# A change to a kernel

A Trainium2 kernel in raw Bass. Each change is traced through the code before it is run; then its result is given, and at the end why.

## The inputs

From the reference program:

~~~python
D_MODEL = 1024
BATCH = 1
SEQ = 512
DEPTH = 2
GRID_W = 64
CTX_LEN = 256
ROPE_BASE = 10000.0
Q_BLOCK = 128
EPS = 1e-6
MLA_HEADS = D_MODEL // 128
MLA_NOPE = 64
MLA_ROPE = 32
MLA_QK = MLA_NOPE + MLA_ROPE
MLA_V = 64
Q_LORA = 3 * D_MODEL // 8
KV_LORA = D_MODEL // 4
MLA_IN = Q_LORA + KV_LORA + MLA_ROPE
CONV_CH = D_MODEL // 2
CONV_K = 31
EVEN_IN = MLA_IN + 2 * CONV_CH
EVEN_OUT = MLA_HEADS * MLA_V + CONV_CH
RW_N = 64
RW_HEADS = D_MODEL // 128
RW_DIM = RW_HEADS * RW_N
DECAY_LORA = 64
ICLR_LORA = 64
GATE_LORA = 128
SHIFT_K = 3
RW_IN = 3 * RW_DIM + 2 * DECAY_LORA + 2 * ICLR_LORA + GATE_LORA
GN_EPS = 64e-5
NA_HEADS = D_MODEL // 128
NA_DIM = 64
WIN_H = 8
WIN_W = 16
NA_IN = 3 * NA_HEADS * NA_DIM
ODD_IN = RW_IN + NA_IN
ODD_OUT = RW_DIM + NA_HEADS * NA_DIM
N_EXPERTS = 16
D_EXPERT = D_MODEL
EC_FACTOR = 2
N_HEADS = 16
HEAD_DIM = D_MODEL // N_HEADS
HD = N_HEADS * HEAD_DIM
ROT_DIM = HEAD_DIM // 4
ROPE_THETA = 500000.0
N_KV_GROUPS = 2
CMP_LEN = 32
def setup_inputs(seed=0):
    out = dict(first_inputs(seed))
    for name, value in second_inputs(seed + 1).items():
        if name != "x":
            out[name + "_2"] = value
    return out
def setup_inputs(seed=0):
    import zlib
    import numpy as np
    out = dict(_drawn_inputs(seed))
    spreads = {}
    factors = {'norm1_g': 3.21,
     'mla_q_norm': 8.0,
     'mla_kv_norm': 7.194,
     'mla_q_g': 8.0,
     'mla_k_g': 8.0,
     'cv_dw_b': 5.405,
     'cv_ln_g': 4.174,
     'cv_ln_b': 8.0,
     'rw_w2': 4.635,
     'rw_k_k': 4.117,
     'rw_k_a': 3.308,
     'rw_r_k': 2.944,
     'rw_gn_g': 5.622,
     'rw_gn_b': 8.0,
     'na_q_g': 8.0,
     'na_k_g': 8.0,
     'na_rpb': 6.93,
     'a_norm_2': 4.938,
     'a_b_f_2': 2.942,
     'a_q_gain_2': 8.0,
     'a_k_gain_2': 7.623,
     'kv_norm_2': 8.0,
     'kc_pe_2': 8.0,
     'vc_pe_2': 63.198,
     'kc_gain_2': 8.0,
     'ks_gain_2': 8.0,
     'kw_gain_2': 8.0,
     'b_norm_2': 8.0,
     'b_b_gate_2': 49.39,
     'b_q_gain_2': 8.0,
     'f_norm_2': 2.744,
     'f_conv_b_2': 5.716}
    for name, (base, spread) in spreads.items():
        noise = np.random.default_rng([zlib.crc32(name.encode()), seed]).standard_normal(out[name].shape)
        drawn = base * np.exp(spread * noise) if base else spread * noise
        out[name] = __import__('jax').numpy.asarray(drawn.astype(out[name].dtype))
    for name, factor in factors.items():
        out[name] = (out[name] * factor).astype(out[name].dtype)
    return out
~~~

## The kernel

This version passes the check below. Parts that the changes do not touch are left out, as marked.

~~~python
from collections import namedtuple
from contextlib import ExitStack
import concourse.bass as bass
import numpy as np
from concourse import mybir
F32 = mybir.dt.float32
F32R = mybir.dt.float32r
I32 = mybir.dt.int32
ALU = mybir.AluOpType
ACT = mybir.ActivationFunctionType
AX_X = mybir.AxisListType.X
P = 128
D = 1024
# ... lines 14 to 18 left out
NT = LT + CT
TOK = SEQ + CTX
# ... lines 21 to 75 left out
def modulation(nc, cT, padded, select4, ada_w, ada_b, modT, ident, first=(), rest=()):
    W, HK, NL, G = 512, 2, 8, 32
    NCH, STEPS = 2, KD // HK
    PER = D // W
    pieces = [(n, g) for n in range(NCH) for g in range(STEPS)]
    wv = ada_w.rearrange("(g k p) n -> g p k n", p=P, k=HK)
    with Stage(nc) as st:
# ... lines 83 to 101 left out
        turned = st.sem("mod_turned")
# ... lines 103 to 128 left out
        def _(pe):
# ... lines 130 to 144 left out
            for c, (n, g) in enumerate(pieces):
# ... lines 146 to 148 left out
                for k in range(HK):
                    for half in range(PER):
                        c0 = (PER * k + half) * G
# ... lines 152 to 189 left out
class Ahead:
    NAMES = ["landed0", "landed1", "landed2", "landed3", "bias_landed", "used", "sums_kept", "summed", "kept", "stored"]
    def __init__(self, nc, ctx, mods, groups, before, sums=None, per=4):
        self.nc, self.before, self.mods, self.per = nc, before, mods, per
# ... lines 194 to 199 left out
        self.b, self.rows = mods["b"], mods["rows"]
# ... lines 201 to 210 left out
    def load(self, eng, s):
        c, g = s // 4, s % 4
        layer, c0 = self.where[c]
# ... lines 214 to 219 left out
        for i, (layer, c0) in enumerate(self.groups):
# ... lines 221 to 227 left out
    def partial(self, pe, c, ps):
# ... lines 229 to 233 left out
        for g in range(4):
            pe.wait_ge(self.landed[g], 16 * (done + 1))
            for k in range(2):
                c0 = 32 * (g % 2 * 2 + k)
# ... lines 238 to 250 left out
    def keep_partial(self, act, c, ps):
# ... lines 252 to 255 left out
        self.nc.scalar.activation(self.part, ps[c % 2][:, :], ACT.Copy).then_inc(self.sums_kept, 1)
    def keep_total(self, act, c, ps):
        act.wait_ge(self.summed, self.before + c + 1)
        self.nc.scalar.activation(self.sums[self.slot(c), c % 4, :], ps[2 + c % 2][0:2, :], ACT.Copy).then_inc(self.kept, 1)
# ... lines 260 to 271 left out
    def store(self, sp, chunks):
        a, n = chunks[0], len(chunks)
        layer, c0 = self.where[a]
# ... lines 275 to 298 left out
        turned = st.sem("turned")
# ... lines 300 to 403 left out
def linear(nc, h, K, w, jobs, RING=3, whole=None, low_from=None, beside=(), mod=None, then=None, early=None, residual=None):
# ... lines 405 to 414 left out
    before = [sum(len(units(p)) for p in pieces[:c]) for c in range(len(pieces) + 1)]
    with Stage(nc) as st:
# ... lines 417 to 449 left out
        def _(pe):
            u = 0
            for c, piece in enumerate(pieces):
                job, a, b = piece
                pe.wait_ge(split, c + 1)
                for unit in units(piece):
                    if u >= NB:
                        pe.wait_ge(kept, u - NB + 1)
                    if job[0] == "tok":
# ... lines 459 to 462 left out
                        cols = slice(t * P, (t + 1) * P)
                    else:
                        f, (r0, r1) = unit
                        out = ps[u % NB][:, 0:r1 - r0]
                        cols = slice(r0, r1)
# ... lines 468 to 496 left out
        def _(dve):
# ... lines 498 to 505 left out
            for i, t in enumerate(whole_tiles):
                cols = slice(t * P, (t + 1) * P)
# ... lines 508 to 529 left out
def normed_linear(nc, x, segments, h, w, jobs, ident, heads=(), RING=3, beside=(), early=None, arrived=None, guest=None):
    hh, hl = h
    PW, NB, HK, HD = 256, 4, KD // 2, 64
# ... lines 533 to 546 left out
    before = [sum(len(units(p)) for p in pieces[:c]) for c in range(len(pieces) + 1)]
    with Stage(nc) as st:
# ... lines 549 to 554 left out
        wide = [P, max([z[1] for z in shapes], default=1), max([z[2] for z in shapes], default=1)]
# ... lines 556 to 565 left out
        normed, turned = st.sem("normed"), st.sem("turned")
# ... lines 567 to 605 left out
        def _(pe):
# ... lines 607 to 619 left out
            for c, piece in enumerate(pieces):
                job, a, b = piece
                pe.wait_ge(split, c + 1)
                for unit in units(piece):
                    if u >= NB:
                        pe.wait_ge(kept, u - NB + 1)
                    if job[0] == "tok":
# ... lines 627 to 630 left out
                        cols = slice(t * P, (t + 1) * P)
                    else:
# ... lines 633 to 635 left out
                        cols = slice(r0, r1)
# ... lines 637 to 651 left out
        def _(act):
# ... lines 653 to 670 left out
            def rows_hi_part(i):
                t = tiles[i]
                gain, shift = column[t]
                cols = slice(t * P, (t + 1) * P)
                for half in range(2):
                    ks = slice(half * HK, (half + 1) * HK)
                    if shift is not None:
                        act.wait_ge(moved, 2 * i + half + 1)
                        nc.scalar.activation(hh[:, ks, cols], part[:, half], ACT.Copy).then_inc(rows_hi, 1)
# ... lines 680 to 719 left out
        def _(dve):
# ... lines 721 to 735 left out
            def shifted_lo(j):
                ks, cols = slice(j % 2 * HK, (j % 2 + 1) * HK), slice(tiles[j // 2] * P, (tiles[j // 2] + 1) * P)
                dve.wait_ge(rows_hi, j + 1)
                tt(hl[:, ks, cols], part[:, j % 2], hh[:, ks, cols].bitcast(F32), ALU.subtract).then_inc(rows_split, 1)
            def rows_lo_part(i):
                t = tiles[i]
                gain, shift = column[t]
                cols = slice(t * P, (t + 1) * P)
# ... lines 744 to 791 left out
            def head_rope(c):
                if c in roped:
# ... lines 794 to 796 left out
                    for y in range(2):
                        ws, other = slice(y * 8, y * 8 + 8), slice(8 - y * 8, 16 - y * 8)
# ... lines 799 to 849 left out
def product_norm(nc, parts, w, x, early, bufs, gain, nT, ffn, side):
    (oh, ol), (hh, hl) = parts, nT
    wh, wl, xn, row = bufs
    HK, NL, NC = KD // 2, 2, 4
    wv = w.rearrange("(g k p) n -> g p k n", p=P, k=HK)
    chunks = [(c0, g) for c0 in (0, 512) for g in range(2)]
    with Stage(nc) as st:
# ... lines 857 to 862 left out
        summed, kept = st.sem("rows_summed"), st.sem("rows_kept")
        squared, total, root_ready = st.sem("squared"), st.sem("squares_added"), st.sem("root_ready")
        eps_ready, row_landed = st.sem("eps_ready"), st.sem("gain_landed")
        normed, turned = st.sem("rows_normed"), st.sem("halves_turned")
# ... lines 867 to 870 left out
        def _(sp):
            for c in range(NL, NC):
                c0, g = chunks[c]
                sp.wait_ge(split, HK + c - NL)
                sp.dma_start(land[:, c % NL, :, :], wv[g][:, :, c0:c0 + 512]).then_inc(landed[c % NL], 16)
# ... lines 876 to 915 left out
        def _(act):
# ... lines 917 to 935 left out
            for c in range(NC):
# ... lines 937 to 941 left out
                for k in range(HK if c == 0 else 0):
                    nc.scalar.activation(wh[:, 0, k, :], land[:, 0, k, :], ACT.Copy).then_inc(hi_ready, 1)
                if c:
                    nc.scalar.activation(wh[:, c % NL, :, :], land[:, c % NL, :, :], ACT.Copy).then_inc(hi_ready, 1)
            for t in range(LT):
                square(t, 0)
            for c in range(ffn.AHEAD):
                act.wait_ge(ffn.early.landed[c], 16)
                nc.scalar.activation(ffn.wh[:, c, :], ffn.early.land[:, c, :], ACT.Copy).then_inc(ffn_hi, 1)
# ... lines 951 to 1018 left out
def head_norm(nc, z, tiles, heads, dim, gain, pre=None, rope=None, scale=1.0, mod=None, pieces=()):
    n = len(tiles)
    with Stage(nc) as st:
# ... lines 1022 to 1060 left out
        def _(dve):
# ... lines 1062 to 1079 left out
            if rope:
                rtiles, c0, halves, w, cos, sin = rope
                W = halves * 2 * w
# ... lines 1083 to 1101 left out
def turn(nc, jobs, ident, split=False, rows=None, beside=(), early=None):
    with Stage(nc) as st:
        ps = [st.ps(f"turn_ps{i}", [P, 512]) for i in range(4)]
        turned = st.sem("turned")
# ... lines 1106 to 1110 left out
        def _(sp):
            if early is not None and rows is not None:
                early.load_first(sp)
            if rows is not None:
                sp.wait_ge(*rows)
# ... lines 1116 to 1134 left out
        def _(act):
            for u, (srcs, dst, _) in enumerate(jobs if split else ()):
                act.wait_ge(turned, u + 1)
                m, c = srcs[0].shape[1], sum(s.shape[0] for s in srcs)
                nc.scalar.activation(dst[0], ps[u % 4][0:m, 0:c], ACT.Copy).then_inc(hi_ready, 1)
# ... lines 1140 to 1152 left out
def turn_stacks(nc, jobs, ident, ahead=(), ahead_landed=None):
    with Stage(nc) as st:
# ... lines 1155 to 1157 left out
        turned = st.sem("turned")
# ... lines 1159 to 1184 left out
        def _(act):
            for u, (src, hi, _) in enumerate(jobs):
                act.wait_ge(turned, u + 1)
                nc.scalar.activation(hi, ps[u % 4][:, 0:src.shape[1] * P], ACT.Copy).then_inc(hi_ready, 1)
# ... lines 1189 to 1198 left out
def paired_attention(nc, groups, ident, early=None, spare=None, bias_landed=None, beside=None):
# ... lines 1200 to 1215 left out
    with Stage(nc) as st:
# ... lines 1217 to 1223 left out
        sm = st.sb("prob_sum", [P, SM])
# ... lines 1225 to 1234 left out
        turned = st.sem("probs_turned")
# ... lines 1236 to 1254 left out
        def _(pe):
# ... lines 1256 to 1270 left out
            def values(c):
# ... lines 1272 to 1283 left out
                for j in range(steps):
                    for y in range(2):
                        i = 2 * c + y
                        mm = nc.tensor.matmul(out[64 * y:64 * y + 64, 0:P], units[i][2][j], pT[:, i % ST, j * P:(j + 1) * P],
                                              start=(fresh and not opening and j == 0), stop=(last and j == steps - 1),
                                              skip_group_check=True)
# ... lines 1290 to 1303 left out
        def _(act):
            def copy(i):
                if i >= ST:
                    act.wait_ge(summed, (i - ST) // 2 + 1)
                for k in range(first[i], first[i + 1]):
                    _, a, b = chunks[k]
                    act.wait_ge(turned, k + 1)
                    nc.scalar.activation(pT[:, i % ST, a:b], pt[k % 2][:, 0:b - a], ACT.Copy).then_inc(tkept, 1)
# ... lines 1312 to 1463 left out
def conv_norm(nc, acc, outT, gain, bias, ident, copy, early):
    W = 4 * P
    with Stage(nc) as st:
# ... lines 1467 to 1470 left out
        rows = [st.ps(f"rows_ps{t}", [P, W]) for t in range(NT)]
        cols = [st.ps(f"columns_ps{i}", [P, 4, P]) for i in range(2)]
        moved = st.sem("rows_moved")
        turned = st.sem("rows_turned")
# ... lines 1475 to 1542 left out
class RowGains:
    def __init__(self, nc, ctx, d, i, rows, mod_dram):
        self.nc, self.rows = nc, rows
        self.shared = ctx.enter_context(nc.sbuf_tensor(f"gains_then_rows_{Stage.turn}", [P, 4, D], F32))
# ... lines 1547 to 1556 left out
def mixture(nc, d, i, x, nt, mod_dram, cst, gains, arrived, landed, loaded):
# ... lines 1558 to 1560 left out
    R = LR + CR
    NS = 2 if CR else 1
    rows_of = [0] * LT + [1] * (nt - LT)
    E = N_EXP
    HK, QK = KD // 2, KD // 4
    LW, CW = D // 2, D // 4
    W = LW + (CW if CR else 0)
# ... lines 1568 to 1579 left out
    with Stage(nc) as st:
# ... lines 1581 to 1587 left out
        rows, ys = [shared[0:R, c, :] for c in range(2)], [shared[:, 2 + c, 0:W] for c in range(2)]
# ... lines 1589 to 1610 left out
        py = st.ps("down_ps", [P, D])
# ... lines 1612 to 1637 left out
        before = list(loaded)
# ... lines 1639 to 1701 left out
        def _(pe):
# ... lines 1703 to 1751 left out
            def latent_part(out, v, g):
# ... lines 1753 to 1755 left out
                for kk in range(QK):
                    k = q * QK + kk
                    for n in range(2):
                        mm = nc.tensor.matmul(out[n * 64:(n + 1) * 64, 0:LW], v[:, k, 0:LR],
                                              land[c][:, kk, n * LW:(n + 1) * LW], start=(k == 0), stop=(k == KD - 1),
                                              skip_group_check=True)
                if not CR:
                    mm.then_inc(used, 1)
            def context_part(out, v, g):
                c = g % NL
                q = order[g][2]
                for kk in range(QK):
                    k = q * QK + kk
                    for n in range(4):
                        mm = nc.tensor.matmul(out[n * 32:(n + 1) * 32, LW:W], v[:, k, LR:R],
                                              land[c][:, kk, n * CW:(n + 1) * CW], start=(k == 0), stop=(k == KD - 1),
                                              skip_group_check=True, tile_position=(0, n * 32))
# ... lines 1773 to 1809 left out
        def _(act):
            def rows_kept(e):
                for half in range(2):
                    act.wait_ge(rows_turned, 2 * e + half + 1)
                    nc.scalar.activation(xs[:, half * HK:(half + 1) * HK, :],
                                         misc[half][:, 0:HK * R].rearrange("p (k r) -> p k r", k=HK),
                                         ACT.Copy).then_inc(xs_ready, 1)
# ... lines 1817 to 1828 left out
            def keep_scores(t):
                act.wait_ge(summed, t + 1)
                nc.scalar.activation(left[:, t * P:(t + 1) * P], scores(t), ACT.Copy).then_inc(scores_kept, 1)
# ... lines 1832 to 1834 left out
            for t in range(nt):
                for half in range(2):
                    act.wait_ge(n_turned, 2 * t + half + 1)
                    nc.scalar.activation(nT[:, half * HK:(half + 1) * HK, t * P:(t + 1) * P],
                                         (p3, py)[t % 2][:, half * 512:(half + 1) * 512]
                                         .rearrange("p (k r) -> p k r", k=HK), ACT.Copy).then_inc(n_kept, 1)
# ... lines 1841 to 1856 left out
        def _(dve):
            chain = Chain(dve, chained)
            tt = nc.vector.tensor_tensor
            wide = [P, nt, E]
# ... lines 1861 to 1888 left out
            tt(ex[:, :, :], pl, m[:, :].unsqueeze(2).broadcast_to(wide), ALU.subtract).then_inc(ready, 1)
# ... lines 1890 to 1892 left out
            tt(ex[:, :, :], ex[:, :, :], s[:, :].unsqueeze(2).broadcast_to(wide), ALU.mult).then_inc(soft, 1)
# ... lines 1894 to 1927 left out
QL, KVL, RD, DQ = 384, 256, 32, 96
CONV = 512
def even_layer(nc, d, x, modT, gates, cst, mod_dram, ahead, next_loads):
    ident = cst["ident"]
    seg = lambda g: [(0, LT, g, None), (LT, CT, g, None)]
    with ExitStack() as ctx:
# ... lines 1934 to 1939 left out
        with ExitStack() as c1:
# ... lines 1941 to 1944 left out
            M = QL + KVL + RD
            with ExitStack() as c2:
                A = sb("conv_a", [P, 4, TOK], c2)
                G = sb("conv_gate", [P, 4, TOK], c2)
# ... lines 1949 to 1963 left out
            Z = sb("qk_0", [P, NT, H8, DQ], c1)
# ... lines 1965 to 1990 left out
            turn(nc, turned(qT), ident, rows=(mod.stored, 32),
                 beside=[(gates[:, row, :], mod_dram[row, 2 * D:3 * D].partition_broadcast(P)) for row in range(2)])
            def assemble(chain):
                last = nc.vector.tensor_copy(Z[:, :, :, 0:64].rearrange("p t h d -> p (t h) d"),
                                             V[:, :, :, 0:64].rearrange("p t h d -> p (t h) d"))
                for t in tiles:
                    last = nc.vector.tensor_copy(Z[:, t, :, 64:DQ], U[:, t, QL + KVL:].unsqueeze(1)
                                                 .broadcast_to([P, H8, RD]))
                chain(last)
            head_norm(nc, Z, tiles, H8, DQ, cst["k_g"], pre=assemble, rope=rope, mod=mod, pieces=range(8, 12))
            turn(nc, turned(kT), ident, rows=(mod.stored, 64), beside=next_loads)
            O = Z[:, :, :, :].rearrange("p t h d -> p (t h d)")[:, NT * H8 * DQ - 4 * TOK:].rearrange("p (k t) -> p k t", k=4)
# ... lines 2003 to 2013 left out
            free = [(Z[:, :, :, :].rearrange("p t h d -> p (t h d)"), 0, 3), (U[:, :, :].rearrange("p t m -> p (t m)"), 4 * TOK, 1),
# ... lines 2015 to 2051 left out
RC = P
NCHUNK = TOK // RC
# ... lines 2054 to 2056 left out
def wkv_direction(nc, back, LW, CC, AD, U, kk, V, YT, BS, S, em, etm, mid, spare, spare2, cst):
    ident = cst["ident"]
    order = [t * RC for t in ((5, 4, 3, 2, 1, 0) if back else (4, 5, 0, 1, 2, 3))]
    lat = [c0 < SEQ for c0 in order]
    lats = [sum(lat[:s]) for s in range(NCHUNK + 1)]
    lv = cst["levels"][:, 1 if back else 0]
    lvT = cst["levels"][:, 0 if back else 1]
    eye = cst["levels"][:, 0, LEVELS - 1, :]
    incl = cst["incl"][:, 1 if back else 0]
    strict = cst["strict"][:, 1 if back else 0]
# ... lines 2067 to 2072 stand in the diff
    with Stage(nc) as st:
        def buf(name, shape=(P, 4, P)):
            return st.sb(name, list(shape))
        def spared(i):
            return spare2[:, i // 2, i % 2 * 512:(i % 2 + 1) * 512].rearrange("p (j t) -> p j t", j=4)
        e1, At0, Rt0, Bt = (spare[:, 0:4, i * P:(i + 1) * P] for i in range(4))
        At, Rt = (At0, spared(0)), (Rt0, spared(1))
        Kt, ke = (buf(n) for n in ("K", "k_eff"))
        later = spared(2)
        blocks = (P, 4, B)
        Lm = [[buf(f"L_off{g}{i}", blocks) for i in range(2)] for g in range(2)]
        Bk, Kk = buf("B_rows", (P, 512)), buf("K_rows", (P, 512))
        Lr, Lb, X, Zb, Pm = ([buf(f"{n}{g}", blocks) for g in range(2)] for n in
                             ("L", "L_between", "X_blocks", "XT_blocks", "prod"))
        Z0, MT, QB, QK = ([buf(f"{n}{g}") for g in range(2)] for n in ("XT", "MT", "QBT", "QKT"))
        Z = (Z0, [spared(5 + g) for g in range(2)])
        rhs, sa = buf("rhs", (P, 512)), buf("sa", (P, 512))
        S0 = [buf(f"S_scaled{i}") for i in range(2)]
# ... lines 2091 to 2097 stand in the diff
        sm = {n: st.sem(n) for n in names}
        block = st.block()
        def v4(ps):
            return ps[:, :].rearrange("p (h t) -> p h t", h=4)
        def b4(ps):
            return ps[:, 0:4 * B].rearrange("p (h t) -> p h t", h=4)
        def wide(mask):
            return mask.unsqueeze(1).broadcast_to([P, 4, mask.shape[1]])
        def perk(v):
            return v.unsqueeze(2).broadcast_to(W4)
        def sl(buf_, c0):
            return buf_[:, :, c0:c0 + RC]
        @block.gpsimd
        def _(pool):
            chain = Chain(pool, sm["pool_chained"])
            tt = nc.gpsimd.tensor_tensor
            def masked_rows(s, n):
                i = LC * s + n
                if i >= 2:
                    pool.wait_ge(sm["prod_done"], 2 * (LV * ((i - 2) // LC) + (i - 2) % LC) + 2)
                for g in range(2):
                    if n == 0:
                        pool.wait_ge(sm["lr_kept"], 2 * s + g + 1)
                    tt(Lm[g][i % 2][:, :, :], Lr[g][:, :, :], wide(lv[:, n + 1, :]), ALU.mult).then_inc(sm["loff"], 1)
            def key_rates(s):
# ... lines 2123 to 2127 left out
                chain(tt(Bt[:, :, :], sl(kk, order[s]), sl(AD, order[s]), ALU.mult))
            def scaled(s):
                r = U[:, 0:4, order[s]:order[s] + RC]
                R = Rt[s % 2]
# ... lines 2132 to 2135 left out
                pool.wait_ge(sm["exp1"], s + 1)
                tt(Bt[:, :, :], Bt[:, :, :], e1[:, :, :], ALU.mult)
                if s:
                    if lat[s - 1]:
                        pool.wait_ge(sm["gram_k"], 2 * lats[s])
                    else:
                        pool.wait_ge(sm["gram_m"], 2 * s)
# ... lines 2143 to 2149 left out
            for s in range(NCHUNK):
                for n in range(LC):
                    if n == LC - 1 and s + 1 < NCHUNK:
                        key_rates(s + 1)
                    masked_rows(s, n)
                if s + 1 < NCHUNK:
                    scaled(s + 1)
        @block.scalar
        def _(act):
            def exponentials(s):
                act.wait_ge(sm["e1_ready"], s + 1)
                nc.scalar.activation(Rt[s % 2][:, :, :], e1[:, :, :], ACT.Exp)
                act.wait_ge(sm["e2_ready"], s + 1)
                nc.scalar.activation(e1[:, :, :], e1[:, :, :], ACT.Exp, scale=-1.0).then_inc(sm["exp1"], 1)
# ... lines 2164 to 2184 stand in the diff
                if s == NCHUNK:
                    break
                for n in range(LV):
                    rows = slice(0, P) if n < LC else co
                    for g in range(2):
                        act.wait_ge(sm["prod_done"], 2 * LV * s + 2 * n + g + 1)
                        nc.scalar.activation(Pm[g][rows, :, :], b4(bp[g])[rows], ACT.Copy).then_inc(sm["prod_kept"], 1)
                    if n == 0:
                        act.wait_ge(sm["turned"], s + 1)
                        nc.scalar.activation(Bk[:, :], m[0][:, :], ACT.Copy)
                        nc.scalar.activation(Kk[:, :], m[1][:, :], ACT.Copy).then_inc(sm["rows_kept"], 1)
                    if n == 2 and s + 1 < NCHUNK:
                        exponentials(s + 1)
        @block.vector
        def _(dve):
# ... lines 2200 to 2202 left out
            def decay_sums(s):
                c0 = order[s]
                if s:
                    dve.wait_ge(sm["bk_ready"], s)
                tt(e1[:, :, :], sl(CC, c0), perk(mid[:, :, c0 // RC]), ALU.subtract).then_inc(sm["e1_ready"], 1)
                dve.wait_ge(sm["e1_ready"], s + 1)
                tt(At[s % 2][:, :, :], e1[:, :, :], sl(LW, c0), ALU.subtract).then_inc(sm["e2_ready"], 1)
            def effective_keys(s):
                c0 = order[s]
                if s:
                    dve.wait_ge(sm["bk_ready"], s)
                chain(stt(out=ke[:, :, :], in0=sl(AD, c0), scalar=1.0, in1=perk(cst["k_a"]), op0=ALU.subtract,
                          op1=ALU.mult))
                stt(out=ke[:, :, :], in0=ke[:, :, :], scalar=1.0, in1=U[:, 4:8, c0:c0 + RC], op0=ALU.add, op1=ALU.mult) \
                    .then_inc(sm["k_eff_ready"], 1)
            def scaled_queries(s):
                A = At[s % 2]
                dve.wait_ge(sm["exp2"], s + 1)
                stt(out=A[:, :, :], in0=sl(kk, order[s]), scalar=-1.0, in1=A[:, :, :], op0=ALU.mult, op1=ALU.mult) \
                    .then_inc(sm["prep"], 1)
            def inverse_start(s):
# ... lines 2224 to 2231 stand in the diff
                    chain(tt(Zb[g][:, :, :], b4(bz[g]), wide(lvT[:, 0, :]), ALU.mult))
                    tt(Zb[g][:, :, :], Zb[g][:, :, :], wide(eye), ALU.add).then_inc(sm["inv_start"], 1)
            def scaled_state(s):
                c = order[s] // RC
                for p0 in (0, 64):
                    ins = tt(S0[s % 2][p0:p0 + 64, :, p0:p0 + 64], S[p0:p0 + 64, :, :],
                             em[p0:p0 + 64, :, c].unsqueeze(2).broadcast_to([64, 4, 64]), ALU.mult)
                ins.then_inc(sm["s0_ready"], 1)
# ... lines 2240 to 2248 left out
            def output_rows(s):
                c0 = order[s]
                dve.wait_ge(sm["y_done"], lats[s] + 1)
                tt(sl(YT, c0), sl(YT, c0), yp, ALU.add).then_inc(sm["y_read"], 1)
            def masked(to, mask, sem, sem_kept, count):
                for g in range(2):
                    dve.wait_ge(sm[sem], count + g + 1)
                    tt(to[g][:, :, :], v4(m[g]), wide(mask), ALU.mult).then_inc(sm[sem_kept], 1)
            for i in range(2):
                last = nc.vector.memset(S0[i][:, :, :], 0.0)
                for g in range(2):
                    last = nc.vector.memset(Z[i][g][:, :, :], 0.0)
# ... lines 2261 to 2265 left out
            for s in range(NCHUNK):
                ahead = s + 1 < NCHUNK
# ... lines 2268 to 2273 left out
                for n in range(LC):
                    i = 2 * LC * s + 2 * n
                    for g in range(2):
                        dve.wait_ge(sm["xz_done"], i + g + 1)
                        if n:
                            dve.wait_ge(sm["z_kept"], i - 2 + g + 1)
                        else:
                            dve.wait_ge(sm["inv_start"], 2 * s + 2)
                        if n < LC - 1:
# ... lines 2283 to 2289 stand in the diff
                        if ahead:
                            decay_sums(s + 1)
                    if n == 2:
                        masked(MT, strict, "gram_m", "mt_kept", 2 * s)
                        if ahead:
                            effective_keys(s + 1)
                    if n == 3:
                        if lat[s]:
                            masked(QK, incl, "gram_k", "qk_kept", 2 * lats[s])
                        if ahead:
# ... lines 2300 to 2306 stand in the diff
            if lat[NCHUNK - 1]:
                output_rows(NCHUNK - 1)
        @block.tensor
        def _(pe):
            mm = nc.tensor.matmul
            def hd(buf_, h):
                return buf_[64 * (h % 2):64 * (h % 2) + 64, h // 2, :]
            def hv(buf_, h):
                return buf_[:, h * 64:(h + 1) * 64]
            def gram(banks, lhs, rh, sem):
                for h in range(8):
                    q, g = h // 2, h % 2
                    ins = mm(banks[g][:, q * P:(q + 1) * P], hd(lhs, h), hd(rh, h), start=True, stop=True,
                             skip_group_check=True)
                    if q == 3:
# ... lines 2322 to 2335 stand in the diff
                pe.wait_ge(sm["x_kept"], 2 * LC * (s + 1))
                pe.wait_ge(sm["z_full"], 2 * (s + 1))
                for h in range(8):
                    ins = mm(hv(m[0], h), Z[s % 2][h % 2][:, h // 2, :], hv(rhs, h), start=True, stop=True,
                             skip_group_check=True)
                ins.then_inc(sm["sa_done"], 1)
            def output_before(s, half):
                c = order[s] // RC
                for j in (2 * half, 2 * half + 1):
                    to = yp[:, j, :]
                    mm(to, S0[s % 2][:, j, :], Rt[s % 2][:, j, :], start=(j == 0), stop=False, skip_group_check=True)
                    for h in (2 * j, 2 * j + 1):
                        mm(to[64 * (h % 2):64 * (h % 2) + 64, :], hv(V[:, c, :], h), QK[h % 2][:, j, :], start=False,
                           stop=False, skip_group_check=True)
            def output_rest(s):
                for j in range(4):
                    for h in (2 * j, 2 * j + 1):
                        ins = mm(yp[64 * (h % 2):64 * (h % 2) + 64, j, :], hv(sa, h), QB[h % 2][:, j, :],
                                 start=False, stop=True, skip_group_check=True)
                ins.then_inc(sm["y_done"], 1)
            def state(s):
# ... lines 2357 to 2360 left out
                for h in range(8):
                    to = m[0][64 * (h % 2):64 * (h % 2) + 64, h // 2 * 64:(h // 2 + 1) * 64]
                    mm(to, hv(Bk, h), hv(sa, h), start=True, stop=False, skip_group_check=True)
                    ins = mm(to, hv(Kk, h), hv(V[:, c, :], h), start=False, stop=True, skip_group_check=True)
# ... lines 2365 to 2367 left out
            def side(s, n):
                A, R = At[s % 2], Rt[s % 2]
                c = order[s] // RC
                if n == 0:
# ... lines 2372 to 2375 left out
                    for i, b in enumerate((Bt, Kt)):
# ... lines 2377 to 2379 left out
                elif n == 1 and lat[s]:
                    pe.wait_ge(sm["rb_ready"], lats[s + 1])
                    pe.wait_ge(sm["rows_kept"], s + 1)
                    gram(m, Bt, R, "gram_q")
                elif n == 2:
                    pe.wait_ge(sm["rows_kept"], s + 1)
                    if lat[s]:
                        pe.wait_ge(sm["qb_kept"], 2 * lats[s + 1])
                    gram(m, Kt, A, "gram_m")
# ... lines 2389 to 2391 left out
                elif n == LV - 1:
# ... lines 2393 to 2396 left out
                    for j in range(4):
                        mm(m[0][:, j * P:(j + 1) * P], A[:, j, :], S0[s % 2][:, j, :], start=True, stop=False,
                           skip_group_check=True)
                        for h in (2 * j, 2 * j + 1):
                            ins = mm(hv(m[0], h), MT[h % 2][:, j, :], hv(V[:, c, :], h), start=False, stop=True,
                                     skip_group_check=True)
                    ins.then_inc(sm["rhs_done"], 1)
            def between(s):
                pe.wait_ge(sm["prod_kept"], 2 * LV * (s + 1))
                pe.wait_ge(sm["x_kept"], 2 * LC * (s + 1))
                pe.wait_ge(sm["rhs_kept"], s + 1)
                for g in range(2):
                    for q in range(4):
                        ins = mm(m[0][co, (4 * g + q) * B:(4 * g + q + 1) * B], X[g][co, q, :], Pm[g][co, q, :],
                                 start=True, stop=True, skip_group_check=True)
                ins.then_inc(sm["final_done"], 1)
            for s in range(NCHUNK):
                A = At[s % 2]
                pe.wait_ge(sm["prep"], s + 1)
# ... lines 2416 to 2431 stand in the diff
                            pe.wait_ge(sm["z_kept"], kept - 2 + g + 1)
# ... lines 2433 to 2455 stand in the diff
                side(s, LV - 1)
                for g in range(2):
                    pe.wait_ge(sm["z_kept"], 2 * LC * s + 2 * LC - 2 + g + 1)
                    for q in range(4):
                        ins = mm(bp[g][co, q * B:(q + 1) * B], Lb[g][ro, q, :], Z[s % 2][g][ro, q, ro], start=True,
                                 stop=True, skip_group_check=True)
                    ins.then_inc(sm["prod_done"], 1)
            between(NCHUNK - 1)
            solve(NCHUNK - 1)
            state(NCHUNK - 1)
def decay_and_rate(nc, dr, T, LW, CC, AD, em, etm, mid, w2, a2, cst, mod):
    back = dr == 1
    p0 = 64 * dr
    with Stage(nc) as st:
        keepm = st.sb("keep", [P, TOK])
        LW2 = st.sb("difference", [P, TOK])
        tot = st.sb("total", [P, 4, NCHUNK])
# ... lines 2473 to 2516 left out
        def _(dve):
# ... lines 2518 to 2522 left out
            for j in range(4):
# ... lines 2524 to 2526 left out
                if back:
                    nc.vector.tensor_copy(tot[:, j, :], by(CC)[:, j, :, RC - 1])
                    chain(nc.vector.tensor_tensor(LW2[:, :], LW[:, j, :], CC[:, j, :], ALU.subtract))
                    last = nc.vector.tensor_tensor(by(CC)[:, j], LW2[:, :].rearrange("p (c t) -> p c t", t=RC),
                                                   tot[:, j, :].unsqueeze(2).broadcast_to([P, NCHUNK, RC]), ALU.add)
# ... lines 2532 to 2536 left out
def head_unit_keys(nc, U, kk, T, cst, mod, loads):
    with Stage(nc) as st:
# ... lines 2539 to 2560 left out
        def _(dve):
            chain = Chain(dve, chained)
            wide = [P, 4, TOK]
# ... lines 2564 to 2599 left out
def group_norm_gate(nc, YT, BS, VT, v_kept, T, g2, cst, catT, g2_dram, loads, landed, early):
    with Stage(nc) as st:
# ... lines 2602 to 2646 left out
        def _(act):
            for j in range(4):
                nc.scalar.activation(inv[:, j, :], BS[:, j, :], ACT.Copy, scale=cst["r_k"][:, j:j + 1]).then_inc(rated, 1)
# ... lines 2650 to 2682 left out
def odd_layer(nc, d, x, modT, gates, cst, mod_dram, ahead, arrived):
# ... lines 2684 to 2686 left out
    with ExitStack() as outer, ExitStack() as ctx:
# ... lines 2688 to 2697 left out
        x_kept = nc.dram_tensor("x_kept", (P, LT, D), F32).ap()
# ... lines 2699 to 2738 left out
        S = sb("state", [P, 4, 64])
# ... lines 2740 to 2887 left out
def conv_ffn(nc, d, layer, x, cst, product, side=None, out=None):
# ... lines 2889 to 2893 left out
    with ExitStack() as ctx:
# ... lines 2895 to 2910 left out
        parts, w_out, out_early, bufs = product
# ... lines 2912 to 2929 left out
        rows = (2, 3, 0, 1)
        @block.sync
        def _(sp):
# ... lines 2933 to 2936 left out
            if out is not None:
# ... lines 2938 to 2940 left out
                sp.wait_ge(row_stored, 16 * len(rows))
        @block.tensor
        def _(pe):
            for c in range(UP):
# ... lines 2945 to 2948 left out
                for k in range(KD):
                    cols = slice(k * P, (k + 1) * P)
# ... lines 2951 to 2972 left out
        def _(act):
            def hi_part(c):
# ... lines 2975 to 2977 left out
                nc.scalar.activation(wh[:, c % NP, :], land[:, c % NL, :], ACT.Copy).then_inc(hi_ready, 1)
            for c in range(CHUNKS):
# ... lines 2980 to 2985 left out
                elif 0 < c <= UP:
                    act.wait_ge(prod, j + 1)
                    nc.scalar.activation(gh[:, j, :], cg[1][j % 2][:, :], ACT.Copy).then_inc(hid_hi, 1)
# ... lines 2989 to 3036 left out
class Positions:
# ... lines 3038 to 3061 left out
    def angles(self, dve, chain):
# ... lines 3063 to 3068 left out
        wide = [P, LT + 1, 16]
        A, M, B = self.a[:, :, :], self.m[:, :, :], self.b[:, :, :]
# ... lines 3071 to 3082 left out
        ts(A, A, lim, -lim, ALU.min, ALU.max).then_inc(self.ready, 1)
# ... lines 3084 to 3092 left out
class Compress:
    after = 1
# ... lines 3095 to 3099 left out
    def enter(self, st, tp, roped):
# ... lines 3101 to 3108 left out
        banks = [b[:, :, :].rearrange("p k t -> p (k t)") for b in tp]
# ... lines 3110 to 3149 left out
    def tensor(self, pe):
        mm, turn = self.nc.tensor.matmul, self.nc.tensor.transpose
# ... lines 3152 to 3182 left out
        ins.then_inc(self.rows, 1)
        for i in range(2, 6):
            stack(i)
    def scalar(self, act):
        def hi(i):
# ... lines 3188 to 3190 left out
            self.nc.scalar.activation(to, self.stack[i % 2][:, 0:n], ACT.Copy).then_inc(self.shi, 1)
# ... lines 3192 to 3199 left out
    def vector(self, dve, chain):
        v, z, ss = self.nc.vector, self.zc[:, 0], self.ss[:, :]
        wide = [P, 2, 64]
# ... lines 3203 to 3215 left out
        dve.wait_ge(self.rows, 1)
# ... lines 3217 to 3227 left out
        for y in range(2):
            ws, other = slice(y * 8, y * 8 + 8), slice(8 - y * 8, 16 - y * 8)
# ... lines 3230 to 3235 left out
def compressed_attention(nc, qs, kch, kcl, ET, mask, gate, cst):
# ... lines 3237 to 3239 left out
    with Stage(nc) as st:
        ST = st.sb("scoresT", [P, 4, SEQ])
        E = st.sb("scores", [P, LT, H16, 32])
# ... lines 3243 to 3245 left out
        sm = st.sb("sum", [P, LT, H16])
# ... lines 3247 to 3257 left out
        turned = st.sem("turned")
# ... lines 3259 to 3286 left out
        def _(act):
            for q in (0, 2):
                act.wait_ge(scored, q + 1)
                nc.scalar.activation(ST[:, q, :], ps[q][:, :], ACT.Copy).then_inc(even_kept, 1)
            for i, t in enumerate(tiles):
# ... lines 3292 to 3294 left out
                if i:
                    act.wait_ge(turned, i)
                    nc.scalar.activation(ET[:, tiles[i - 1]].rearrange("p q n -> p (q n)"), ps[(i - 1) % 2][:, :],
                                         ACT.Copy).then_inc(tkept, 1)
# ... lines 3299 to 3305 left out
        def _(dve):
            chain = Chain(dve, chained)
            tt = nc.vector.tensor_tensor
            def subtracted(i):
                t = tiles[i]
                e, m = E[:, t, :, 0:blocks[t]], mx[:, t, :]
                wide = [P, H16, blocks[t]]
# ... lines 3313 to 3315 left out
                tt(e, e, m.unsqueeze(2).broadcast_to(wide), ALU.subtract).then_inc(sub, 1)
            def normalised(i):
                t = tiles[i]
                e, z = E[:, t, :, 0:blocks[t]], sm[:, t, :]
                wide = [P, H16, blocks[t]]
# ... lines 3321 to 3329 left out
                tt(e, e, z.unsqueeze(2).broadcast_to(wide), ALU.mult).then_inc(probs, 1)
# ... lines 3331 to 3344 left out
        turned = st.sem("gates_turned")
# ... lines 3346 to 3443 left out
def build(nc, d, out):
    with ExitStack() as ctx:
# ... lines 3446 to 3451 left out
        wide = ["q_g", "k_g", "na_q_g", "na_k_g", "a_q_gain", "a_k_gain", "b_q_gain", "kc_gain", "ks_gain",
# ... lines 3453 to 3473 left out
        def ahead(c, groups, before, sums=None, per=4):
# ... lines 3475 to 3491 left out
def host_inputs(a):
# ... lines 3493 to 3526 left out
    before = (i[:, None] < i[None, :]).astype(np.float32)
# ... lines 3528 to 3530 left out
    lv = np.stack([(b[:, None] // (2 * s) == b[None, :] // (2 * s)) & (b[:, None] // s > b[None, :] // s)
# ... lines 3532 to 3573 left out
~~~

## The check

Each version is built for the chip and then run in the instruction-level simulator with its race detector on. The run must end, and the outputs must be finite and agree with the reference within bounds. A version can fail by a data race, a semaphore race, a deadlock, NaN or inf, wrong values, a read of memory that it has not written, or a refusal by the build. The simulator fills memory that was never written with NaN and refuses most reads of bytes that still belong to an earlier tile.

## Change 1, to the kernel above

~~~diff
--- before.py
+++ after.py
@@ -2067,6 +2067,7 @@
     W4 = [P, 4, P]
     B = RC // 2
     half = [slice(0, B), slice(B, RC)]
+    other = (half[1], half[0])
     ro, co = (half[0], half[1]) if back else (half[1], half[0])
     LV = LEVELS - 1
     LC = LV - 1
@@ -2091,7 +2092,7 @@
         bp, bx, bz = ([st.ps(f"{n}{g}", [P, 512]) for g in range(2)] for n in ("prod_ps", "x_ps", "z_ps"))
         m = [st.ps(f"side_ps{g}", [P, 512]) for g in range(2)]
         yp = m[1][:, :].rearrange("p (j t) -> p j t", j=4)
-        names = ["e1_ready", "e2_ready", "exp1", "exp2", "prep", "turned", "rows_kept", "gram_x", "gram_z", "gram_m",
+        names = ["e1_ready", "e2_ready", "exp1", "exp2", "prep", "turned", "rows_kept", "gram_x", "gram_l", "gram_z", "gram_m",
                  "gram_q", "gram_k", "lr_kept", "between_kept", "final_done", "z_full", "inv_start", "mt_kept", "qb_kept", "qk_kept", "loff", "prod_done",
                  "prod_kept", "xz_done", "x_kept", "z_kept", "s0_ready", "rhs_done", "rhs_kept", "sa_done", "sa_kept",
                  "y_done", "y_read", "state_done", "state_read", "chained", "k_eff_ready", "bk_ready", "rb_ready", "pool_chained"]
@@ -2164,21 +2165,20 @@
                 nc.scalar.activation(At[s % 2][:, :, :], At[s % 2][:, :, :], ACT.Exp).then_inc(sm["exp2"], 1)
             exponentials(0)
             for s in range(NCHUNK + 1):
-                if s < NCHUNK:
-                    if s:
-                        act.wait_ge(sm["loff"], 2 * LC * s)
-                        act.wait_ge(sm["inv_start"], 2 * s)
-                    for g in range(2):
-                        act.wait_ge(sm["gram_x"], 2 * s + g + 1)
-                        nc.scalar.activation(Lr[g][:, :, :], b4(bx[g]), ACT.Copy).then_inc(sm["lr_kept"], 1)
-                    for g in range(2):
-                        nc.scalar.activation(Lb[g][ro, :, :], bx[g][ro, 4 * B:8 * B].rearrange("p (h t) -> p h t", h=4),
-                                             ACT.Copy).then_inc(sm["between_kept"], 1)
                 if s:
                     act.wait_ge(sm["final_done"], s)
                     for g in range(2):
                         nc.scalar.activation(Z[(s - 1) % 2][g][co, :, ro], m[0][co, g * 4 * B:(g + 1) * 4 * B]
                                              .rearrange("p (h t) -> p h t", h=4), ACT.Copy).then_inc(sm["z_full"], 1)
+                if s < NCHUNK:
+                    if s:
+                        act.wait_ge(sm["loff"], 2 * LC * s)
+                    for g in range(2):
+                        act.wait_ge(sm["gram_l"], 2 * s + g + 1)
+                        nc.scalar.activation(Lr[g][:, :, :], b4(bp[g]), ACT.Copy).then_inc(sm["lr_kept"], 1)
+                    for g in range(2):
+                        nc.scalar.activation(Lb[g][ro, :, :], bp[g][ro, 4 * B:8 * B].rearrange("p (h t) -> p h t", h=4),
+                                             ACT.Copy).then_inc(sm["between_kept"], 1)
                 if s:
                     act.wait_ge(sm["sa_done"], s)
                     nc.scalar.activation(sa[:, :], m[0][:, :], ACT.Copy).then_inc(sm["sa_kept"], 1)
@@ -2224,8 +2224,8 @@
                 if s:
                     dve.wait_ge(sm["final_done"], s)
                 for g in range(2):
-                    dve.wait_ge(sm["lr_kept"], 2 * s + g + 1)
-                    chain(tt(X[g][:, :, :], Lr[g][:, :, :], wide(lv[:, 0, :]), ALU.mult))
+                    dve.wait_ge(sm["gram_x"], 2 * s + g + 1)
+                    chain(tt(X[g][:, :, :], b4(bx[g]), wide(lv[:, 0, :]), ALU.mult))
                     tt(X[g][:, :, :], X[g][:, :, :], wide(eye), ALU.add)
                 for g in range(2):
                     dve.wait_ge(sm["gram_z"], 2 * s + g + 1)
@@ -2283,7 +2283,7 @@
                             tt(Zb[g][:, :, :], Zb[g][:, :, :], b4(bz[g]), ALU.add).then_inc(sm["z_kept"], 1)
                             tt(X[g][:, :, :], X[g][:, :, :], b4(bx[g]), ALU.add).then_inc(sm["x_kept"], 1)
                         else:
-                            tt(Z[s % 2][g][ro, :, ro], Zb[g][ro, :, :], b4(bz[g])[ro], ALU.add).then_inc(sm["z_kept"], 1)
+                            tt(Z[s % 2][g][ro, :, ro], Zb[g][co, :, :], b4(bz[g])[co], ALU.add).then_inc(sm["z_kept"], 1)
                     if n == 1:
                         if lat[s]:
                             masked(QB, incl, "gram_q", "qb_kept", 2 * lats[s])
@@ -2300,7 +2300,7 @@
                             scaled_queries(s + 1)
                 for g in range(2):
                     tt(X[g][co, :, :], X[g][co, :, :], b4(bx[g])[co], ALU.add)
-                    tt(Z[s % 2][g][co, :, co], Zb[g][co, :, :], b4(bz[g])[co], ALU.add).then_inc(sm["x_kept"], 1)
+                    tt(Z[s % 2][g][co, :, co], Zb[g][ro, :, :], b4(bz[g])[ro], ALU.add).then_inc(sm["x_kept"], 1)
                 dve.wait_ge(sm["rhs_done"], s + 1)
                 nc.vector.tensor_copy(rhs[:, :], m[0][:, :]).then_inc(sm["rhs_kept"], 1)
             new_state(NCHUNK - 1)
@@ -2322,14 +2322,15 @@
                         ins.then_inc(sm[sem], 1)
             def gram_blocks(banks, lhs, rh, parts, sem):
                 for q in range(4):
-                    for i, (rows, cols, c0) in enumerate(parts):
+                    for i, (to, rows, cols, c0) in enumerate(parts):
                         for g in range(2):
                             h = 2 * q + g
-                            ins = mm(banks[g][rows, c0 + q * B:c0 + (q + 1) * B], hd(lhs, h)[:, rows], hd(rh, h)[:, cols],
+                            ins = mm(banks[g][to, c0 + q * B:c0 + (q + 1) * B], hd(lhs, h)[:, rows], hd(rh, h)[:, cols],
                                      start=True, stop=True, skip_group_check=True)
                             if q == 3 and i == len(parts) - 1:
                                 ins.then_inc(sm[sem], 1)
-            diagonal = [(half[0], half[0], 0), (half[1], half[1], 0)]
+            diagonal = [(hb, hb, hb, 0) for hb in half]
+            swapped = [(o, hb, hb, 0) for hb, o in zip(half, other)]
             def solve(s):
                 if lat[s]:
                     output_before(s, 0)
@@ -2416,16 +2417,19 @@
                 pe.wait_ge(sm["bk_ready"], s + 1)
                 if s:
                     pe.wait_ge(sm["x_kept"], 2 * LC * s)
-                gram_blocks(bx, A, Bt, diagonal + [(ro, co, 4 * B)], "gram_x")
+                gram_blocks(bx, A, Bt, diagonal, "gram_x")
                 if s:
                     between(s - 1)
-                gram_blocks(bz, Bt, A, diagonal, "gram_z")
+                gram_blocks(bp, A, Bt, swapped + [(ro, ro, co, 4 * B)], "gram_l")
+                gram_blocks(bz, Bt, A, swapped, "gram_z")
                 if s:
                     solve(s - 1)
                     state(s - 1)
                 for n in range(LC):
                     i = 2 * LV * s + 2 * n
                     kept = 2 * LC * s + 2 * n
+                    if n == 0:
+                        pe.wait_ge(sm["between_kept"], 2 * s + 2)
                     for g in range(2):
                         pe.wait_ge(sm["loff"], kept + g + 1)
                         if n:
@@ -2433,23 +2437,21 @@
                         else:
                             pe.wait_ge(sm["inv_start"], 2 * s + g + 1)
                         for q in range(4):
-                            for hb in half:
-                                ins = mm(bp[g][hb, q * B:(q + 1) * B], Lm[g][(LC * s + n) % 2][hb, q, :], Zb[g][hb, q, :],
+                            for hb, o in zip(half, other):
+                                ins = mm(bp[g][hb, q * B:(q + 1) * B], Lm[g][(LC * s + n) % 2][o, q, :], Zb[g][o, q, :],
                                          start=True, stop=True, skip_group_check=True)
                         ins.then_inc(sm["prod_done"], 1)
-                    if n == 0:
-                        pe.wait_ge(sm["between_kept"], 2 * s + 2)
                     for g in range(2):
                         pe.wait_ge(sm["prod_kept"], i + g + 1)
                         if n:
                             pe.wait_ge(sm["x_kept"], kept - 2 + g + 1)
                         for q in range(4):
                             cols = slice(q * B, (q + 1) * B)
-                            for hb in half if n < LC - 1 else [co]:
-                                mm(bx[g][hb, cols], Pm[g][hb, q, :], X[g][hb, q, :], start=True, stop=True,
-                                   skip_group_check=True)
-                            for hb in half:
-                                ins = mm(bz[g][hb, cols], X[g][hb, q, :], Pm[g][hb, q, :], start=True, stop=True,
+                            for hb, o in zip(half, other):
+                                if n < LC - 1 or hb == co:
+                                    mm(bx[g][hb, cols], Pm[g][hb, q, :], X[g][hb, q, :], start=True, stop=True,
+                                       skip_group_check=True)
+                                ins = mm(bz[g][o, cols], X[g][hb, q, :], Pm[g][hb, q, :], start=True, stop=True,
                                          skip_group_check=True)
                         ins.then_inc(sm["xz_done"], 1)
                     side(s, n)
~~~

### Trace

1. Hunks in order.
 - `other` is added: the two halves in reverse.
 - Semaphore `gram_l` is added.
 - ACT: the `z_full` copy moves ahead of the `Lr`/`Lb` copies. Those now read `bp` after `gram_l`, and the `inv_start` wait is gone.
 - DVE `inverse_start`: `X` comes from `bx` after `gram_x`, not from `Lr`.
 - DVE: `Z[ro,:,ro]` reads `Zb[co]`/`bz[co]`; `Z[co,:,co]` reads `Zb[ro]`/`bz[ro]`.
 - PE: `gram_blocks` takes a target half, and the `swapped` list is new.
 - PE: `bx` gets the diagonal blocks only, `bp` gets the swapped blocks and the between block after `between(s - 1)`, and `bz` gets swapped blocks.
 - PE: the `between_kept` wait moves before the first products. The products read `Lm[o]`, `Zb[o]` and write `bp[hb]`; `bz` is written at `o`.

2. Layout. With B = 64, `swapped` is (half1, half0, half0, 0) and (half0, half1, half1, 0). So `bp[64:128, 0:256]` holds diagonal block 0 and `bp[0:64, 0:256]` holds block 1. `Lr`, `Lm`, `bz` and `Zb` all carry block hb on partitions o. The product `bp[g][hb]` = `Lm[o]`.T @ `Zb[o]` is block hb on hb, so `Pm[hb]` matches `X[hb]`. `bx[hb]` stays on hb. `bz[o]` = `X[hb]`.T @ `Pm[hb]` is block hb on o, which matches `Zb[o]`. Layouts agree for every trip.

3. Do the masks survive the swap? `lv[:, n + 1, :]` is [P, 64], compares `b // (2 * s)` and `b // s`, and now multiplies the other block. For strides that fit in a 64-block the pattern repeats exactly after a shift by 64, so both halves want the same mask. `eye` likewise. The construction of `b` is left out; the printed formula and the 64-column width support equal halves.

4. Final assembly. Block ro of the transposed inverse sits on co, so `Z[ro,:,ro]` from `Zb[co] + bz[co]` is right, and `Z[co,:,co]` from `Zb[ro] + bz[ro]` likewise. At n = LC-1 `bz` is written at both o, since only the `bx` matmul is under `n < LC - 1 or hb == co`. `X[co]` needs `bx[co]`, and that is written. The last product reads `Lb[ro]` and `Z[ro,:,ro]`, both on ro. `Lb` comes from the part (ro, ro, co, 256), the same matrix as before.

5. Operand legality. The new DVE ops take one SBUF and one PSUM input on the same half and write the other half of SBUF. The Trainium skill's VectorE hang needs two SBUF tensor inputs in different quadrants; here there is one SBUF input. It treats a different output quadrant only as a reason to hold the instruction. The new `bp` products have both operands on o and the output on hb, and the `bz` ones have them the other way round, so a 64-row tile meets a 64-column tile; the gram of odd heads into half0 already pairs unlike halves.

6. Could row tiles collide? In `bp[g]`, the products into half0 come from row half1 and those into half1 from row half0: one row tile per quadrant. `bz[g][o]` comes only from row hb. `gram_blocks` writes bank g wholly from row tile g. Between gram and product on a bank stand complete reads by ACT or DVE (steps 7 and 8). The Trainium skill's measured collision is per bank × quadrant; no quadrant gets two row tiles close together.

7. `bp` reuse. Before `gram_l` of s, `bp` held the last product of s-1. `between(s-1)` waits `prod_kept >= 2*LV*s`, which includes both copies of n = LV-1. For s = 0 nothing precedes. After `gram_l`, ACT reads columns 0:256 into `Lr` and 256:512 into `Lb`. PE waits `between_kept >= 2s+2` before any n = 0 product, and `loff` implies `lr_kept`. So neither the overwrite nor a same-bank access by ACT and PE remains possible. `gram_l` fires for g at q = 3 on the last part, after all writes to bank g; with three parts i = 2.

8. `bx` reuse. `gram_x` of s waits `x_kept >= 2*LC*s`: 2(LC-1) increments from the loop plus 2 at the end per step. The last increment sits on the Z op after the `bx[co]` read. DVE then reads `bx[g]` after `gram_x >= 2s+g+1`, with `chain` after each. PE's first later write to `bx` follows `inv_start >= 2s+1` and then `2s+2`, whose ops come after both chained reads. Closed. `bz` is read by DVE before `inv_start` 2s+2, and its n = 0 write comes after that wait. Its last reader at the end of a step carries `x_kept`, ahead of `gram_z`.

9. The removed `inv_start` wait on ACT guarded `Lr` against DVE's read. DVE no longer reads `Lr`; the remaining reader is Pool, guarded by `loff >= 2*LC*s`. `Lb` of s-1 is read by the final products, and ACT has passed their `prod_done` while copying `Pm`.

10. `X` overwrite. `inverse_start(s)` waits `final_done >= s`, so `between(s-1)` has read `X[co]`; the earlier PE reads of `X` precede it. In DVE, the read of `Zb` at n = LC-1 follows the `z_kept` wait for n = LC-2, which covers both halves.

11. Cycle check at s = 1. PE: `gram_x`, then `between(0)`, needing `rhs_kept` 1, given at the end of DVE's step 0. ACT meets `final_done` 1, copies to `Z`, then waits `gram_l` 3, 4. PE issues `gram_l` and `gram_z` with no wait on ACT, then `solve(0)` waits `z_full` 2, already on its way. ACT's `loff` 2*LC was met in step 0. Then `Lr` copies, Pool masks, `sa_done`. At s = NCHUNK ACT does `z_full`, skips the copies and goes on to `sa`. No cycle appears.

12. `gram_z` is later than before; does Pool overwrite `Bt` too early? The guard in `key_rates` is in left-out lines. `turned` and `gram_q` use `Bt` after `gram_z` on PE, so a guard that protects those also covers it.

13. `m[0]`: `between` writes it and ACT reads it before `z_full`; `solve` waits `z_full`. The read now happens earlier.

14. Forecast: no fault found. The riskiest new access is the gram written into `bp` amid its use as product bank; `prod_kept` inside `between(s - 1)` and the early `between_kept` wait close it. Residual doubt lies in the mask construction and the cross-half DVE write.

Verdict before the run: it passes the check (chance of passing: 88 in 100).

### Result

The version passed the check. It also gave the right result on a Trainium2 chip.

## Why change 1 passed

A near version failed with a data race:

~~~text
PsumBankConflict: PSUM bank conflict (core 0): Activation READ(x_ps0_27) and the earlier DVE READ(x_ps0_27) both use PSUM bank 2, partitions 64-95, and nothing orders them: the earlier instruction is DVE instruction #1289 and engine Activation is only synchronized with DVE instructions through #1286.
Prior Instruction I-15340 : DVE TensorTensor wait:S[gram_x_27]>=1 out=[dt.float32@X_blocks0_27_set:[[256, 128], [1, 256]]] in=[dt.float32@x_ps0_27_set:[[512, 128], [1, 256]], dt.float32@levels_set:[[896, 128], [0, 4], [1, 64]]] op=AluOpType.mult  update:S[chained_27]++1
[cut]
~~~

From that version to this one:

~~~diff
--- before.py
+++ after.py
@@ -2166,9 +2166,4 @@
             exponentials(0)
             for s in range(NCHUNK + 1):
-                if s < NCHUNK:
-                    for g in range(2):
-                        act.wait_ge(sm["gram_x"], 2 * s + g + 1)
-                        nc.scalar.activation(Lb[g][ro, :, :], bx[g][ro, 4 * B:8 * B].rearrange("p (h t) -> p h t", h=4),
-                                             ACT.Copy).then_inc(sm["between_kept"], 1)
                 if s:
                     act.wait_ge(sm["final_done"], s)
@@ -2182,4 +2177,7 @@
                         act.wait_ge(sm["gram_l"], 2 * s + g + 1)
                         nc.scalar.activation(Lr[g][:, :, :], b4(bp[g]), ACT.Copy).then_inc(sm["lr_kept"], 1)
+                    for g in range(2):
+                        nc.scalar.activation(Lb[g][ro, :, :], bp[g][ro, 4 * B:8 * B].rearrange("p (h t) -> p h t", h=4),
+                                             ACT.Copy).then_inc(sm["between_kept"], 1)
                 if s:
                     act.wait_ge(sm["sa_done"], s)
@@ -2420,8 +2418,8 @@
                 if s:
                     pe.wait_ge(sm["x_kept"], 2 * LC * s)
-                gram_blocks(bx, A, Bt, diagonal + [(ro, ro, co, 4 * B)], "gram_x")
+                gram_blocks(bx, A, Bt, diagonal, "gram_x")
                 if s:
                     between(s - 1)
-                gram_blocks(bp, A, Bt, swapped, "gram_l")
+                gram_blocks(bp, A, Bt, swapped + [(ro, ro, co, 4 * B)], "gram_l")
                 gram_blocks(bz, Bt, A, swapped, "gram_z")
                 if s:
@@ -2431,4 +2429,6 @@
                     i = 2 * LV * s + 2 * n
                     kept = 2 * LC * s + 2 * n
+                    if n == 0:
+                        pe.wait_ge(sm["between_kept"], 2 * s + 2)
                     for g in range(2):
                         pe.wait_ge(sm["loff"], kept + g + 1)
@@ -2442,6 +2442,4 @@
                                          start=True, stop=True, skip_group_check=True)
                         ins.then_inc(sm["prod_done"], 1)
-                    if n == 0:
-                        pe.wait_ge(sm["between_kept"], 2 * s + 2)
                     for g in range(2):
                         pe.wait_ge(sm["prod_kept"], i + g + 1)
~~~

The likeliest break is two engines using one PSUM bank at once. `inverse_start` now reads `b4(bx[g])` directly on DVE after `gram_x`. In the near version ACT also read `bx[g][ro, 4 * B:8 * B]` for `Lb`, after the same `gram_x`. Neither engine waited for the other. The message names that pair: at `gram_x` >= 1, DVE's `mult` read and an Activation read share bank 2, partitions 64-95. DVE takes columns 0-255 and ACT 256-511, yet the bank is the same.

The rule comes from the message and from the Trainium skill's PSUM page: different engines collide per bank and quadrant, two reads included, even at disjoint columns.

Here the between block goes to `bp` with `swapped + [(ro, ro, co, 4 * B)]`. ACT takes both `Lr` and `Lb` from `bp`, and DVE alone evacuates `bx`. That makes `bp` shared by ACT's reads and PE's products, so `pe.wait_ge(sm["between_kept"], 2 * s + 2)` now stands before the n = 0 products. The kernel before the change was protected differently: only ACT read the fresh gram in `bx`, and DVE built `X` from `Lr` in SBUF after `lr_kept`.

The trace in hindsight. The forecast was right. Steps 7 and 8 decided it: `bp` is protected by `prod_kept` and the earlier `between_kept` wait, and `bx` is read by DVE before PE rewrites it. There is a gap: step 8 orders DVE against PE but never asks whether ACT also reads `bx` after `gram_x`, the pair that broke the near version. Steps 1 and 7 record that ACT now reads `Lb` from `bp`, but neither says that this leaves DVE as the only reader of `bx`. Step 3 rested partly on the left-out mask construction, and step 12 on the left-out guard in `key_rates`. The passing results settle both for this case, along with the cross-half DVE write, since the chip run was also right.

To carry over. When a second engine starts reading a PSUM bank directly, list every other engine that reads any column of that bank after the same semaphore. Reads by different engines at disjoint columns of one bank and quadrant still need an order.
